# A change to a kernel

A Trainium2 kernel in raw Bass. Each change is traced through the code before it is run; then its result is given, and at the end why.

## The inputs

From the reference program:

~~~python
D_MODEL = 1024
BATCH = 1
SEQ = 256
DEPTH = 2
GRID_W = 64
CTX_LEN = 256
ROPE_THETA = 10000.0
NORM_EPS = 1e-6
SUBLN_EPS = 1e-5
LN_EPS = 1e-5
Q_BLOCK = 128
A_GROUPS = 8
A_WIDTH = D_MODEL // 2
A_GROUP_DIM = A_WIDTH // A_GROUPS
A_CHUNK = 128
B_HEADS = 4
B_HEAD_DIM = 64
B_V_DIM = 2 * B_HEAD_DIM
B_WIDTH = B_HEADS * B_V_DIM
B_QK = B_HEADS * 2 * B_HEAD_DIM
EVEN_IN = 3 * A_WIDTH + 2 * B_QK + 2 * B_WIDTH
EVEN_MIX = A_WIDTH + B_WIDTH
EVEN_SPLITS = (A_WIDTH, 2 * A_WIDTH, 3 * A_WIDTH, 3 * A_WIDTH + B_QK,
               3 * A_WIDTH + 2 * B_QK, 3 * A_WIDTH + 2 * B_QK + B_WIDTH)
C_HEADS = 8
C_NOPE = 128
C_ROPE = 64
C_V = 128
C_Q_RANK = 256
C_KV_RANK = 128
C_WIDTH = C_HEADS * C_V
ODD_IN = C_Q_RANK + C_KV_RANK + C_ROPE + C_WIDTH
ODD_SPLITS = (C_Q_RANK, C_Q_RANK + C_KV_RANK, C_Q_RANK + C_KV_RANK + C_ROPE)
N_EVEN = (DEPTH + 1) // 2
N_ODD = DEPTH // 2
F32 = jnp.float32
HEAD_DIM = 64
HEADS_A = 8
HEADS_B = 8
HEADS_C = 8
WIDTH = HEADS_A * HEAD_DIM
def setup_inputs(seed=0):
    out = dict(first_inputs(seed))
    for name, value in second_inputs(seed + 1).items():
        if name != "x":
            out[name + "_2"] = value
    return out
def setup_inputs(seed=0):
    import zlib
    import numpy as np
    out = dict(_drawn_inputs(seed))
    spreads = {}
    factors = {'norm_w': 8.0,
     'ada_b': 5.768,
     'a_bs': 8.0,
     'a_ln_w': 8.0,
     'a_ln_b': 8.0,
     'b_lq1': 8.0,
     'b_lk1': 4.053,
     'b_lq2': 189.136,
     'b_lk2': 8.0,
     'b_subln_w': 8.0,
     'c_q_norm_w': 8.0,
     'c_wq_b': 2.697,
     'c_kv_norm_w': 8.0,
     'final_w': 2.702,
     'norm_gain_2': 4.118,
     'forget_bias_2': 2.866}
    for name, (base, spread) in spreads.items():
        noise = np.random.default_rng([zlib.crc32(name.encode()), seed]).standard_normal(out[name].shape)
        drawn = base * np.exp(spread * noise) if base else spread * noise
        out[name] = __import__('jax').numpy.asarray(drawn.astype(out[name].dtype))
    for name, factor in factors.items():
        out[name] = (out[name] * factor).astype(out[name].dtype)
    return out
~~~

## The kernel

This version passes the check below. Parts that the changes do not touch are left out, as marked.

~~~python
from contextlib import ExitStack
import numpy as np
import concourse.bass as bass
import concourse.mybir as mybir
F32 = mybir.dt.float32
F32R = mybir.dt.float32r
I32 = mybir.dt.int32
ALU = mybir.AluOpType
ACT = mybir.ActivationFunctionType
AX_X = mybir.AxisListType.X
P = 128
D = 1024
KT = D // P
SEQ = 256
TOK = 512
LAT, CTX = slice(0, SEQ), slice(SEQ, TOK)
NORMED, EARLY = (LAT, CTX), (CTX, LAT)
GRID_W = 64
NORM_EPS = 1e-6
# ... lines 20 to 27 left out
QK_SCALE = 0.125
# ... lines 29 to 33 left out
MERGE0 = MISC0 + N_SMALL
IDX_SCALE = float(HEADS) ** -0.5 * float(HEAD_DIM) ** -0.5
TOPK = 64
LAYERS_2 = 2
MASKED = -1e30
# ... lines 39 to 46 stand in the diff
NTRIP = 12
def constants():
    pos = np.arange(SEQ)
    half = B_HEAD_DIM // 2
    inv = np.float32(10000.0) ** (-np.arange(0, half, 2, dtype=np.float32) / np.float32(half))
    row = (pos // GRID_W).astype(np.float32)[:, None] * inv[None, :]
    col = (pos % GRID_W).astype(np.float32)[:, None] * inv[None, :]
# ... lines 54 to 88 left out
    for half in range(2):
# ... lines 90 to 95 left out
    last = {"av": "act", "au": "act", "bv": "act", "bq": "act", "bk": "act", "az": "dve", "bz": "dve", "eout": "dve",
            "ckv": "act", "kr": "act", "cq": "act", "cz": "dve", "oout": "dve",
            "qi": "act", "q": "act", "k": "act", "g": "dve", "out": "dve"}
# ... lines 99 to 117 left out
C0, C1, C2 = len(L0_CHUNKS), len(L1_CHUNKS), len(B2_CHUNKS)
B1_CHUNKS = L0_CHUNKS + L1_CHUNKS
CB = C0 + C1
NADA = 3 * KT
# ... lines 122 to 126 left out
RB = CB
# ... lines 128 to 137 left out
G2_OF = {(k, i): g for g, (k, i, e, c) in enumerate(G2)}
# ... lines 139 to 173 left out
MIX_ORDER = [i for s in sorted(L0_SPLITS) for i in L0_SPLITS[s]]
# ... lines 175 to 181 left out
HALVED = 5
# ... lines 183 to 190 left out
FEW_SLOT, LOG_SLOT, ROWS_SLOT, DECAY_SLOT = 9, 18, 20, 21
NORM_SLOT = {1: (0, 1), 2: (2, 3, 4), 3: (5, 6, 7)}
X_SLOT = {52 + k: k for k in range(KT)}
DECAY_ROWS = (0, 64, 96)
# ... lines 195 to 200 stand in the diff
ROPE_ORDER = [name for _, name in ROPE_ORDER]
def rope_number(pair):
    return ROPE_ORDER.index(("k", pair))
def rope_free(pair):
# ... lines 205 to 240 left out
TB, NT2 = len(TR1), len(TR2)
# ... lines 242 to 248 left out
def weight_source(t, name, i, layer=None):
    def cols(w, c0, n):
        return w.rearrange("(k p) m -> p k m", p=P)[:, :, c0:c0 + n]
# ... lines 252 to 263 left out
    if name == "cz":
        return cols(ow, C_Q_RANK + C_KV_RANK + C_ROPE + P * i, P)
    if name == "wkv":
        return cols(t["c_wkv_b"][0], WEL * i, WEL)
    if name == "wq":
        return cols(t["c_wq_b"][0], 2 * C_QH * i, 2 * C_QH)
    if name == "oout":
        return cols(t["odd_w_out"][0], P * i, P)
# ... lines 272 to 277 stand in the diff
    if name == "qi":
        return cols(w, IDX0 + P * i, P)
    if name == "misc":
        return cols(w, MISC0, N_SMALL)
    if name == "merge":
        b, half, j = i
        return cols(w, MERGE0 + BRANCH_ORDER[b] * D + 512 * half, 512)[:, 2 * j:2 * j + 2, :]
# ... lines 285 to 299 left out
def build_program(nc, t, out):
    with ExitStack() as ctx:
# ... lines 302 to 305 left out
        def sem(name):
            return ctx.enter_context(nc.semaphore(name))
# ... lines 308 to 311 left out
        x_t = sb("x_t", [P, KT, TOK])
        h_hi, h_lo = sb("h_hi", [P, KT, TOK], F32R), sb("h_lo", [P, KT, TOK], F32R)
        raw = sb("raw", [P, NRAW, WEL])
        w_hi, w_lo = sb("w_hi", [P, NSPLIT, WEL], F32R), sb("w_lo", [P, NSPLIT, WEL], F32R)
        work = sb("work", [P, 12288])
        const = sb("const", [P, K_END])
        ones = sb("ones", [P, P])
        vec = sb("vec", [P, V_END])
# ... lines 320 to 322 left out
        scr = sb("scr", [P, 2, TOK])
# ... lines 324 to 334 left out
        col = sb("col", [P, 4, 4])
        gain2_0 = sb("gain2_0", [P, KT])
        small = sb("small", [P, 64])
# ... lines 338 to 340 left out
        ident = const[:, K_ID:K_ID + P]
# ... lines 342 to 390 left out
        qi_h, ki_h = x_t[:, 0:4, CTX], x_t[:, 4, CTX]
        g_hi = m_hi[:, 0:NTRIP * SEQ].rearrange("p (t n) -> p t n", t=NTRIP)
        g_lo = m_lo[:, 0:NTRIP * SEQ].rearrange("p (t n) -> p t n", t=NTRIP)
        fbias = sb("fbias", [P, LAYERS_2, HEADS])
        pick = sb("pick", [P, HEADS], F32R)
        decays = [h_hi[:, 0, EARLY[lay]] for lay in range(LAYERS_2)]
        misc_raw = prob[:, :, :].rearrange("p a (k m) -> p (a k) m", m=P)[:, :, 0:N_SMALL]
# ... lines 398 to 404 stand in the diff
        vec_in, ident_in, const_in, ws_in, ln_in, lam_in, misc_in, stored = (
            sem("vec_in"), sem("ident_in"), sem("const_in"), sem("ws_in"), sem("ln_in"), sem("lam_in"),
            sem("misc_in"), sem("stored"))
        ones_set, eps_set, lam_set = sem("ones_set"), sem("eps_set"), sem("lam_set")
# ... lines 409 to 413 left out
        hi_done, lo_done = sem("hi_done"), sem("lo_done")
        proj_done, half_done = sem("proj_done"), sem("half_done")
        freed = {"act": sem("freed_act"), "dve": sem("freed_dve")}
        tr_done, tr_free = sem("tr_done"), sem("tr_free")
        sq_done, sq_added = sem("sq_done"), sem("sq_added")
        x_squared = sem("x_squared")
        stat_mm, col_set, rs_set = sem("stat_mm"), sem("col_set"), sem("rs_set")
# ... lines 421 to 444 left out
        decay_set = sem("decay_set")
        is_done, is_relu, is_acc = sem("is_done"), sem("is_relu"), sem("is_acc")
        sc2_done, neg_set, exp2_set, prob2_set, pv2_done, o2_set = (
            sem("sc2_done"), sem("neg_set"), sem("exp2_set"), sem("prob2_set"), sem("pv2_done"), sem("o2_set"))
# ... lines 449 to 456 stand in the diff
        def layer_gain(lay, k):
            c = V_GAIN2 + KT * lay + k
            return vec[:, c:c + 1] if lay else gain2_0[:, k:k + 1]
        def square_sums(s, nt):
            return sc[:, 1, 0:nt] if s in (2, 3) else ac[:, 0:nt]
        def token_tile(cols, n):
            return slice(cols.start + P * n, cols.start + P * n + P)
        def merge_turned(lay, half, n):
# ... lines 465 to 472 stand in the diff
            if r >= RB:
                return B2_CHUNKS[(r - RB) % C2][0]
            return B1_CHUNKS[r][0]
        def source_at(r):
            if r >= RB:
                return weight_source(t, *B2_CHUNKS[(r - RB) % C2], (r - RB) // C2)
            return weight_source(t, *B1_CHUNKS[r])
        vec_sources = ((V_C, t["c"].rearrange("a (k p) -> (a k) p", p=P)),
                       (V_CCTX, t["c_ctx"].rearrange("(k p) -> k p", p=P)),
                       (V_NORM, t["norm_w"].rearrange("l (k p) -> (l k) p", p=P)),
# ... lines 483 to 489 stand in the diff
        def ada_bank(n):
            if n >= ADA_FIRST:
                return bank(G1_OF[("ada", n)]), bank(G1_OF[("adat", n)])
            place = (sc[:, 1, :], ac[:, :])[n % 2]
            return place, place
        def sums_ready(n):
            return (ada_summed, n + 1) if n < ADA_FIRST else (proj_done, G1_OF[("ada", n)] + 1)
# ... lines 497 to 500 left out
        def group_bank_free(eng, g, lay):
            groups, free = (G1, FREE1) if lay is None else (G2, FREE2)
            if g >= NBANK:
                who = groups[g - NBANK][2]
                base = 0 if lay is None else FREED1[who] + lay * FREED2[who]
                eng.wait_ge(freed[who], base + free[g - NBANK])
        def proj_ready(eng, g, lay):
            eng.wait_ge(proj_done, (g if lay is None else GB + lay * NG2 + g) + 1)
        def freed_at(g, lay):
            groups, free = (G1, FREE1) if lay is None else (G2, FREE2)
            who = groups[g][2]
            return freed[who], (0 if lay is None else FREED1[who] + lay * FREED2[who]) + free[g]
        def weights_used(eng, r):
# ... lines 514 to 519 stand in the diff
            else:
                eng.wait_ge(proj_done, LAST_GROUP[before] + 1)
        def split_slot(r):
            return w_hi[:, r % NSPLIT, :], w_lo[:, r % NSPLIT, :]
        def split_views(r):
            name = chunk_at(r)
            kt, cols = (KT, P) if name == "kr" else chunk_shape(name)
# ... lines 527 to 542 left out
        def flat_len(r):
            kt, cols = chunk_shape(chunk_at(r))
            return kt * cols
        @block.sync
        def _(sp):
            sp.dma_start(const[:, K_ID:K_ID + P], t["consts"][:, K_ID:K_ID + P]).then_inc(ident_in, 16)
            for n in range(2):
                sp.dma_start(x_tok[:, n, :], t["x"][0, P * n:P * n + P, :]).then_inc(x_in[n], 16)
                sp.dma_start(x_tok[:, 2 + n, :], t["ctx"][0, P * n:P * n + P, :]).then_inc(x_in[2 + n], 16)
            def load_raw(r):
                if r >= NRAW:
                    sp.wait_ge(lo_done, r - NRAW + 1)
                src = source_at(r)
                dst = raw[:, r % NRAW, 0:flat_len(r)].rearrange("p (k m) -> p k m", k=src.shape[1])
                sp.dma_start(dst, src).then_inc(landed[r % NRAW], 16)
            def load_ada(n):
                if n >= NADA_RAW:
                    sp.wait_ge(*sums_ready(n - NADA_RAW))
# ... lines 561 to 569 left out
            load_raw(0)
            load_raw(1)
            load_ada(2)
            load_raw(2)
            for n in range(3, ADA_FIRST):
# ... lines 575 to 580 stand in the diff
                    for a, b in ((0, K_ID), (K_ID + P, K_END)):
                        sp.dma_start(const[:, a:b], t["consts"][:, a:b]).then_inc(const_in, 16)
                    for j, name in enumerate(("b_lq1", "b_lk1", "b_lq2", "b_lk2")):
                        sp.dma_start(lamt[:, j, :], t[name].broadcast_to([P, B_HEAD_DIM])).then_inc(lam_in, 16)
                    for lay in range(LAYERS_2):
                        sp.dma_start(fbias[:, lay, :], t["forget_bias_2"][lay:lay + 1].broadcast_to([P, HEADS]))\
                            .then_inc(lam_in, 16)
                    sp.dma_start(lnw, t["a_ln_w"].broadcast_to([P, A_WIDTH])).then_inc(ln_in, 16)
                    sp.dma_start(lnb, t["a_ln_b"].broadcast_to([P, A_WIDTH])).then_inc(ln_in, 16)
                    by_half = t["a_bs"][0].rearrange("(m e) q -> e m q", e=2)
                    for e in range(2):
# ... lines 592 to 601 stand in the diff
            pool.memset(cond32[:], 0.0).then_inc(cond_zero, 1)
            pool.memset(ones[:], 1.0).then_inc(ones_set, 1)
            pool.memset(eps_rms[:], NORM_EPS).then_inc(eps_set, 1)
            pool.memset(eps_ln[:], LN_EPS).then_inc(eps_set, 1)
            pool.wait_ge(tr_done, TB)
# ... lines 607 to 611 left out
        def _(act):
            steps = [0]
            def after(ins):
                steps[0] += 1
                ins.then_inc(act_step, 1)
                act.wait_ge(act_step, steps[0])
            def split_hi(r):
                if r >= RB + LAYERS_2 * C2:
                    return
                act.wait_ge(landed[r % NRAW], 16 * (r // NRAW + 1))
                if r >= NSPLIT:
                    weights_used(act, r)
                for src, hi, _ in split_pieces(r):
                    last = nc.scalar.activation(hi, src, ACT.Copy)
                last.then_inc(hi_done, 1)
# ... lines 627 to 630 left out
            def norm_hi(u, k, cols, shift):
                act.wait_ge(n_tmp, u + 1)
                if shift is None:
                    nc.scalar.activation(h_hi[:, k, cols], ntmp[:, u % 4, :], ACT.Copy).then_inc(n_hi, 1)
# ... lines 635 to 637 left out
            def turned(use, dst, src):
                act.wait_ge(tr_done, use + 1)
                nc.scalar.activation(dst, src, ACT.Copy).then_inc(tr_free, 1)
            def early_h_hi(lay, k):
                if k == 0 and lay == 0:
                    act.wait_ge(gain_set, 1)
                nc.scalar.activation(h_hi[:, k, EARLY[lay]], x_t[:, k, LAT], ACT.Copy, scale=layer_gain(lay, k))\
                    .then_inc(early_hi, 1)
# ... lines 646 to 718 left out
            def l0_evacuate(c):
# ... lines 720 to 729 left out
                elif kind in ("bq", "bk"):
                    n = 2 * i + (kind == "bk")
                    scale = QK_SCALE if kind == "bq" else 1.0
# ... lines 733 to 741 left out
            def l0_exp(u):
                nk = TOK if u % 4 < 2 else SEQ
                for a in range(2):
# ... lines 745 to 748 left out
                    nc.scalar.activation(expd[:, a, 0:nk], sc[:, a, 0:nk], ACT.Exp, bias=small[:, n % 8:n % 8 + 1],
                                         accum_out=small[:, 8 + n % 8:9 + n % 8]).then_inc(exp_set, 1)
# ... lines 751 to 801 left out
            for m in range(KT + 1):
                if m >= 1:
                    cols = slice(0, TOK) if m <= HALVED else LAT
# ... lines 805 to 861 left out
            for s in range(L1_IN + L1_DRAIN):
# ... lines 863 to 890 left out
                if s in L1_PAIR:
                    for u in (2 * L1_PAIR[s], 2 * L1_PAIR[s] + 1):
# ... lines 893 to 895 left out
                        nc.scalar.activation(expd[:, u % 2, :], sc[:, u % 2, :], ACT.Exp, bias=small[:, n % 8:n % 8 + 1],
                                             accum_out=small[:, 8 + n % 8:9 + n % 8]).then_inc(exp_set, 1)
            for m in range(KT + 1):
                if 1 <= m < KT:
                    split_hi(C0 + L1_IN + m + AHEAD)
                if m >= 1:
# ... lines 902 to 904 left out
                    nc.scalar.activation(scr[:, (m - 1) % 2, SEQ:TOK], x_t[:, m - 1, LAT], ACT.Square,
                                         scale=vec[:, V_FINAL + m - 1:V_FINAL + m]).then_inc(sq_done, 1)
                if m == MISC_M:
                    misc_split_hi(0)
            for lay in range(LAYERS_2):
                def h_evacuate(c):
                    for kind, i, _ in chunk_groups(*B2_CHUNKS[c]):
# ... lines 912 to 918 left out
                        elif kind in ("q", "k"):
                            scale = QK_SCALE if kind == "q" else 1.0
                            if BRANCH_ORDER[i // 4] == FORGET:
                                dst = q_h if kind == "q" else k_h
                                nc.scalar.activation(dst[:, i % NQK, :], src, ACT.Copy, scale=scale).then_inc(freed["act"], 1)
                            else:
                                h_rope_input(rope_free(i), kind == "k", scale, src)
                        elif kind == "v":
                            b, n = i
                            if b:
                                act.wait_ge(pv2_done, lay * NTRIP + 4 * b)
                            nc.scalar.activation(v_h[:, n, :], bank(g), ACT.Copy).then_inc(freed["act"], 1)
                        elif kind == "g":
                            if i >= 2:
                                act.wait_ge(*freed_at(G2_OF[("g", i - 2)], lay))
                            if i < 2:
                                act.wait_ge(is_acc, lay * 16 + (12 if i == 0 else 16))
                            nc.scalar.activation(tanh[:, i % 2, 0:SEQ], src, ACT.Tanh, scale=0.5).then_inc(tanh_set, 1)
                        elif kind == "merge":
                            b, half, n = i
                            q = 3 * half + b
                            if q >= 2:
                                act.wait_ge(*freed_at(G2_OF[("y", ((q - 2) % 3, (q - 2) // 3, n))], lay))
                            nc.scalar.activation(gate_h[:, gate_slot(b, half, n), :], bank(g), ACT.Tanh, scale=0.5)\
                                .then_inc(freed["act"], 1)
                def h_rope_input(n, place, scale, src):
                    act.wait_ge(rope_out, ROPES1 + lay * ROPES2 + n)
                    nc.scalar.activation(rope[:, int(place), :], src, ACT.Copy, scale=scale).then_inc(freed["act"], 1)
                def h_turned(use):
# ... lines 948 to 954 left out
                    elif kind == "mt":
                        _, tiles, hi, _ = merge_turned(lay, *i)
                        act.wait_ge(tr_done, at + 1)
                        nc.scalar.activation(hi, tiles, ACT.Copy, scale=0.5).then_inc(tr_free, 1)
                    else:
                        if i >= 2:
                            act.wait_ge(pv2_done, lay * NTRIP + i // 2)
                        turned(at, prob_t[:, i % 2, 0:384], src[:, 0:384])
                split_hi(pos(0, lay) + AHEAD)
                act.wait_ge(misc_mm, lay + 1)
                act.wait_ge(rope_out, ROPES1 + lay * ROPES2)
                nc.scalar.activation(misc_sb, ac[few_rows, 0:SEQ], ACT.Copy).then_inc(misc_set, 1)
                nc.scalar.activation(ki_h[0:HEAD_DIM, :], ac[0:HEAD_DIM, 0:SEQ], ACT.Copy)
# ... lines 968 to 973 stand in the diff
                    t = VALUE_SLOT.get(s - 1)
                    if t is not None:
                        act.wait_ge(pv2_done, lay * NTRIP + t + 1)
                        nc.scalar.activation(o_h[:, t, :], ac[:, SEQ * (t % 2):SEQ * (t % 2) + SEQ], ACT.Copy).then_inc(o2_set, 1)
                    if s >= 2 and s - 2 < C2 and s <= B2_IN + 1 and B2_CHUNKS[s - 2][0] == "g":
                        i = B2_CHUNKS[s - 2][1]
                        act.wait_ge(og_set, lay * NTRIP + i + 1)
                        nc.scalar.activation(g_hi[:, i, :], ntmp[:, 2 * (i % 2) + 1, :], ACT.Copy).then_inc(g_hi_set, 1)
# ... lines 982 to 987 left out
                    if s == LOG_SLOT:
# ... lines 989 to 991 left out
                        nc.scalar.activation(lfa, lfa, ACT.Ln, bias=ones[:, 0:1]).then_inc(fe_set, 1)
# ... lines 993 to 995 left out
                    if s in IDX_SLOT:
                        m = IDX_SLOT[s]
                        act.wait_ge(is_done, lay * (HEADS // 2) + m + 1)
                        if m == 3:
                            act.wait_ge(*freed_at(G2_OF[("g", 0)], lay))
                        for n in (2 * m, 2 * m + 1):
                            if n >= 2:
                                act.wait_ge(is_acc, lay * 16 + 2 * (n - 1))
                            nc.scalar.activation(relu[:, n % 2, :], sc[:, n % 2, 0:384], ACT.Relu).then_inc(is_relu, 1)
                    t = PAIR_SLOT.get(s)
                    if t is not None:
                        for u in (2 * t, 2 * t + 1):
                            if u >= 2:
                                act.wait_ge(tr_done, TB + lay * NT2 + TR2_OF[("p", u - 2)] + 1)
                            for i, (a, b) in enumerate(((0, 128), (128, 384))):
                                act.wait_ge(neg_set, lay * 48 + 2 * u + i + 1)
                                j = 2 * (u % 4) + i
                                nc.scalar.activation(expd[:, u % 2, a:b], neg_s[:, u % 2, a:b], ACT.Exp, scale=-1.0,
                                                     bias=small[:, j:j + 1], accum_out=small[:, 8 + j:9 + j])\
                                    .then_inc(exp2_set, 1)
                        for u in (2 * t, 2 * t + 1):
                            act.wait_ge(recip_set, lay * 24 + u + 1)
                            for i, (a, b) in enumerate(((0, 128), (128, 384))):
# ... lines 1019 to 1045 stand in the diff
            def after(ins):
                steps[0] += 1
                ins.then_inc(dve_step, 1)
                dve.wait_ge(dve_step, steps[0])
            def split_lo(r):
                if r >= RB + LAYERS_2 * C2:
                    return
                dve.wait_ge(hi_done, r + 1)
                for src, hi, lo in split_pieces(r):
                    last = nc.vector.tensor_tensor(lo, src, hi.bitcast(F32), ALU.subtract)
                last.then_inc(lo_done, 1)
            rotations = [0]
            def add_square(s, k, n):
                dve.wait_ge(sq_done, KT * (s - 1) + k + 1)
                if k in (0, KT - 1):
                    return
                if k == 1 and rotations[0]:
                    dve.wait_ge(rope_out, rotations[0])
                if k >= 2:
                    dve.wait_ge(sq_added, (KT - 2) * (s - 1) + k - 1)
                nc.vector.tensor_tensor(rs_t[:, 0:n], scr[:, 0, 0:n] if k == 1 else rs_t[:, 0:n], scr[:, k % 2, 0:n], ALU.add)\
                    .then_inc(sq_added, 1)
            def newton(y, term, v):
                after(nc.vector.scalar_tensor_tensor(term, y, -0.5, y, ALU.mult, ALU.mult))
                after(nc.vector.tensor_tensor(term, term, v, ALU.mult))
                return nc.vector.scalar_tensor_tensor(y, term, 1.5, y, ALU.add, ALU.mult)
# ... lines 1072 to 1086 left out
            def norm_rsqrt(s, nt):
                v, term, y = col[:, 0, 0:nt], col[:, 1, 0:nt], col[:, 2, 0:nt]
                if s:
                    dve.wait_ge(stat_mm, s)
# ... lines 1091 to 1093 left out
            def two_norms_rsqrt(s, nt):
                v, term, y = col[:, 0, 0:2 * nt], col[:, 1, 0:2 * nt], col[:, 2, 0:2 * nt]
# ... lines 1096 to 1147 left out
            def ada_finish(n):
                q = ADA_QUANTUM[n]
                layer, m0 = q // 12, 2 * (q % 12)
                dve.wait_ge(*sums_turned(n))
                col = V_ADAB + NADA * layer + m0
# ... lines 1153 to 1229 left out
            def product_lo(i):
                n = MIX_ORDER.index(i)
                dve.wait_ge(m_hi_set, n + 1)
                cols = slice(TOK * i, TOK * i + TOK)
                nc.vector.tensor_tensor(m_lo[:, cols], prod_e[:, n % NMIX, :], m_hi[:, cols].bitcast(F32), ALU.subtract)\
                    .then_inc(m_lo_set, 1)
            def head_rsqrt(j):
                dve.wait_ge(tr_free, TR1_OF[("hs", j)] + 1)
                v, term, y, sums = (lnst[:, r, :] for r in range(4))
# ... lines 1239 to 1328 left out
            def l1_tmp(v):
                k, half = norm_tile(1, v)
                cols, rows = ((LAT, sc[:, 0, LAT]), (CTX, ctx_rows))[half]
# ... lines 1332 to 1467 left out
            for lay in range(LAYERS_2):
                masks = (mask[:, P:SEQ], mask)
                def h_evacuate(c):
                    for kind, i, _ in chunk_groups(*B2_CHUNKS[c]):
# ... lines 1472 to 1484 left out
                        elif kind == "y":
# ... lines 1486 to 1493 left out
                            if b:
                                dve.wait_ge(*freed_at(g, lay))
                                add = nc.vector.tensor_tensor(acc_h[:, n, :], acc_h[:, n, :], dst, ALU.add)
# ... lines 1497 to 1522 left out
                def head_scores(u):
# ... lines 1524 to 1527 left out
                    for i, (a, b) in enumerate(tile_cols):
                        bias = sel[:, a:b] if branch == SELECT else masks[i]
                        col = 2 * (u % 4) + i
# ... lines 1531 to 1549 left out
                for s in range(B2_IN + B2_DRAIN):
# ... lines 1551 to 1581 left out
                    if s - 1 in MERGE_TURN:
                        for n in range(2):
                            use, tiles, hi, lo = merge_turned(lay, MERGE_TURN[s - 1], n)
                            dve.wait_ge(tr_free, use + 1)
                            nc.vector.scalar_tensor_tensor(lo, tiles, 0.5, hi.bitcast(F32), ALU.mult, ALU.subtract)\
                                .then_inc(mg_lo, 1)
# ... lines 1588 to 1598 left out
                    if s == FEW_SLOT:
                        dve.wait_ge(tr_free, TB + lay * NT2 + TR2_OF[("misc", 0)] + 1)
# ... lines 1601 to 1618 left out
                    if s == DECAY_SLOT + 1:
                        dve.wait_ge(tr_free, TB + lay * NT2 + TR2_OF[("cf", 0)] + 1)
# ... lines 1621 to 1627 left out
                    if s == MISC_SLOT and lay + 1 < LAYERS_2:
                        misc_split_lo(lay + 1)
                    if s in IDX_SLOT:
                        index_add(2 * IDX_SLOT[s])
                        index_add(2 * IDX_SLOT[s] + 1)
                    if s in TOPK_SLOTS:
# ... lines 1634 to 1640 stand in the diff
                        h_evacuate(B2_IN + m - 1)
                    if 2 <= m < KT:
# ... lines 1643 to 1660 stand in the diff
                if use >= 2:
                    pe.wait_ge(tr_free, use - 1)
            def products(dst, term, first, final):
                lh, ll, rh, rl = term
                nc.tensor.matmul(dst, lh, rh, start=first, stop=False)
                nc.tensor.matmul(dst, lh, rl, start=False, stop=False)
                return nc.tensor.matmul(dst, ll, rh, start=False, stop=final)
            def chunk_terms(kind, i, c, lay):
                wh, wl = split_views(pos(c, lay))
# ... lines 1670 to 1695 left out
            def project(c, lay=None, part=(0.0, 1.0), moving=None, order=range(KT)):
                chunks = B1_CHUNKS if lay is None else B2_CHUNKS
                of = G1_OF if lay is None else G2_OF
                if part[0] == 0:
                    pe.wait_ge(lo_done, pos(c, lay) + 1)
                for kind, i, _ in chunk_groups(*chunks[c]):
                    g = of[(kind, i)]
                    terms, n = chunk_terms(kind, i, c, lay)
                    kt = len(terms)
                    k0, k1 = int(part[0] * kt), int(part[1] * kt)
                    if k0 == 0:
                        group_bank_free(pe, g, lay)
                    for n_k in range(k0, k1):
                        k = order[n_k]
                        if moving is not None:
                            pe.wait_ge(moving[0], moving[1](k))
                        last = products(bank(g)[:, 0:n], terms[k], n_k == 0, n_k == kt - 1)
                    if k1 == kt:
                        last.then_inc(proj_done, 1)
            def project_tokens(c, lay):
                kind, (*out_cols, j) = B2_CHUNKS[c]
                b = out_cols[0]
                wh, wl = split_views(pos(c, lay))
# ... lines 1719 to 1722 left out
                for n in range(2):
# ... lines 1724 to 1726 left out
                    for e in range(2):
# ... lines 1728 to 1730 left out
                        else:
                            tok = token_tile(NORMED[lay], n)
                            rows = h_hi[:, k, tok], h_lo[:, k, tok]
                        last = products(bank(g), (*rows, wh[:, e, :], wl[:, e, :]), k == 0, k == kt - 1)
                    if k == kt - 1:
                        last.then_inc(proj_done, 1)
                if is_partial(*B2_CHUNKS[c]):
                    last.then_inc(half_done, 1)
            def condition(n):
# ... lines 1740 to 1749 left out
                last.then_inc(ada_summed if n < ADA_FIRST else proj_done, 1)
            def condition_turn(n):
# ... lines 1752 to 1756 left out
                last.then_inc(ada_turned if n < ADA_FIRST else proj_done, 1)
            def sum_squares(s, nt):
                pe.wait_ge(sq_added, (KT - 2) * s)
                sums = square_sums(s, nt)
                for i in range(nt):
                    nc.tensor.matmul(sums[:, i:i + 1], rs_t[:, P * i:P * i + P], ones[:, 0:1], start=(i == 0), stop=False)
                pe.wait_ge(sq_done, KT * s)
                for i in range(nt):
                    last = nc.tensor.matmul(sums[:, i:i + 1], scr[:, (KT - 1) % 2, P * i:P * i + P], ones[:, 0:1], start=False,
                                            stop=(i == nt - 1))
                last.then_inc(stat_mm, 1)
            def spread(s, nt):
                pe.wait_ge(col_set, s + 1)
                for i in range(nt):
                    last = nc.tensor.matmul(sc[:, 0, P * i:P * i + P], col[:, 2, i:i + 1].broadcast_to([P, P]), ident,
# ... lines 1772 to 1778 stand in the diff
                pe.wait_ge(x_in[n], 16)
            def held_part(pair, chunks):
                for c in chunks:
                    project(c, part=(2 * pair / KT, (2 * pair + 2) / KT), moving=(n_lo, lambda k: 2 * k + 2))
# ... lines 1783 to 1807 left out
            def l0_scores(u):
                h, i = u // 4, u % 4
                keys = slice(0, TOK) if i < 2 else CTX
                if i == 0:
                    pe.wait_ge(rope_out, 2 * h + 2)
                    pe.wait_ge(*freed_at(G1_OF[("bk", h)], None))
# ... lines 1814 to 1821 left out
            def turn_probs(use, ready, src, nk):
                pe.wait_ge(*ready)
# ... lines 1824 to 1913 left out
            early, ready = 7 / KT, (m_lo_set, lambda k: MIX_ORDER.index(k) + 1)
# ... lines 1915 to 1918 left out
            def half_project(m, cols, dst):
                wh, wl = split_views(pos(L0_IN + m, None))
# ... lines 1921 to 1978 left out
            for s in range(L1_IN):
# ... lines 1980 to 1983 left out
                if s < L1_IN:
                    name = L1_CHUNKS[s][0]
                    ready = None
                    if name == "ckv":
                        ready = (n_lo, lambda k: 3 * KT + k + 1)
                    elif name == "wkv":
                        ready = (lat_lo, lambda k: 2)
                    elif name == "wq":
                        ready = (lat_lo, lambda k: 1)
# ... lines 1993 to 2015 left out
                    elif s == 3:
                        project(C0 + s, part=(0.0, 0.75))
                        pe.wait_ge(ctx_col, 1)
                        for i in range(2):
                            last = nc.tensor.matmul(ctx_rows[:, P * i:P * i + P], col[:, 2, 2 + i:3 + i].broadcast_to([P, P]),
                                                    ident, start=True, stop=True)
# ... lines 2022 to 2043 left out
            for lay in range(LAYERS_2):
# ... lines 2045 to 2102 left out
                def turn_merged(half, n):
                    use = TR2_OF[("mt", (half, n))]
                    bank_t = turn2_bank(use)
                    if half:
                        pe.wait_ge(mg_lo, lay * 4 + n + 1)
                    pe.wait_ge(mg_set, lay * 4 + 2 * half + n + 1)
                    for m in range(4):
                        last = nc.tensor.transpose(bank_t[:, P * m:P * m + P], acc_h[:, n, P * m:P * m + P], ident)
                    last.then_inc(tr_done, 1)
                for s in range(B2_IN):
# ... lines 2113 to 2119 left out
                    ready = None
                    if (kind, i) == ("q", 0):
                        ready = (n_lo, lambda k: 4 * KT + lay * KT + k + 1)
# ... lines 2123 to 2126 left out
                    if s == 0:
                        bank_t = turn2_bank(TR2_OF[("misc", 0)])
                        pe.wait_ge(tr_free, TB + lay * NT2)
# ... lines 2130 to 2140 left out
                    if s - 1 in PAIR_SLOT:
                        for v in (2 * PAIR_SLOT[s - 1], 2 * PAIR_SLOT[s - 1] + 1):
                            bank_t = turn2_bank(TR2_OF[("p", v)])
                            pe.wait_ge(prob2_set, lay * 48 + 2 * v + 2)
                            for j in range(3):
                                last = nc.tensor.transpose(bank_t[:, P * j:P * j + P], expd[:, v % 2, P * j:P * j + P], ident)
                            last.then_inc(tr_done, 1)
                    if s in VALUE_SLOT:
                        pair_values(VALUE_SLOT[s])
# ... lines 2150 to 2164 stand in the diff
                project(B2_IN + 1, lay, part=(0.0, 0.5))
                turn_merged(1, 1)
                project(B2_IN + 2, lay, part=(0.0, 0.5))
# ... lines 2168 to 2182 stand in the diff
        'w_out_2', 'final_gain_2']
_OUTS = [((1, SEQ, D), 'float32')]
def kernel(**inputs):
    import numpy as _np
# ... lines 2187 to 2201 left out
~~~

## The check

Each version is built for the chip and then run in the instruction-level simulator with its race detector on. The run must end, and the outputs must be finite and agree with the reference within bounds. A version can fail by a data race, a semaphore race, a deadlock, NaN or inf, wrong values, a read of memory that it has not written, or a refusal by the build. The simulator fills memory that was never written with NaN and refuses most reads of bytes that still belong to an earlier tile.

## Change 1, to the kernel above

~~~diff
--- before.py
+++ after.py
@@ -39,8 +39,8 @@
 TAKEN = -3e38
 NRAW, NSPLIT, NBANK = 4, 3, 3
 WEL = 1024
-V_C, V_CCTX, V_NORM, V_ADAB, V_FINAL, V_GAIN2, V_FGAIN2, V_SUBLN, V_QN, V_KVN, V_END = (
-    0, 8, 16, 32, 80, 88, 104, 112, 113, 115, 116)
+V_C, V_CCTX, V_NORM, V_ADAB, V_FINAL, V_GAIN2, V_SUBLN, V_QN, V_KVN, V_END = (
+    0, 8, 16, 32, 80, 88, 104, 105, 107, 108)
 K_AXC, K_AXS, K_PRC, K_PRS, K_ID, K_MASK, K_CUM, K_END = 0, 256, 512, 768, 1024, 1152, 1408, 1664
 CAUSAL, FORGET, SELECT = 0, 2, 1
 BRANCH_ORDER = (CAUSAL, FORGET, SELECT)
@@ -195,6 +195,9 @@
 N_DECAY = 104
 B2_IN, B2_DRAIN = C2 - KT, 2
 MERGE_TURN = {B2_CHUNKS.index(("branch", (2, half, 1))) + (2, 1)[half]: half for half in range(2)}
+LAST = LAYERS_2 - 1
+RESIDUAL_SLOT = {60 + 2 * n: n for n in range(4)}
+GAIN_SLOT = 2 * C2 - 10
 ROPES1, ROPES2 = 2 * B_HEADS + 1 + 4, 1 + 2 + 8
 ROPE_ORDER = sorted([(KI_SLOT, "ki")] + [(s, ("qi", i)) for s, i in QI_SLOT.items()]
                     + [(s + 1, c) for s, c in enumerate(B2_CHUNKS) if c[0] == "k" and BRANCH_ORDER[c[1] // 4] != FORGET])
@@ -272,6 +275,8 @@
     if name == "branch":
         b, half, j = i
         return cols(t["w_branch_2"][layer, BRANCH_ORDER[b]], 512 * half, 512)[:, 2 * j:2 * j + 2, :]
+    if name == "out" and layer == LAST:
+        return cols(t["w_out_2"][layer], 512 * (i // 4), 512)[:, 2 * (i % 4):2 * (i % 4) + 2, :]
     if name == "out":
         return cols(t["w_out_2"][layer], P * i, P)
     w = t["w_in_2"][layer]
@@ -398,7 +403,8 @@
         misc_parts = [w[:, 3072:3072 + KT * N_SMALL].rearrange("p (k m) -> p k m", k=KT) for w in (m_hi, m_lo)]
         misc_split = [(misc_raw, *misc_parts)]
         y_tok = work[:, 0:2048].rearrange("p (i c) -> p i c", i=2)
-        y_cm = work[:, 2048:4096].rearrange("p (k n) -> p k n", k=KT)
+        last_gain = work[:, 3072:4096]
+        y_squares = small[:, 40:44]
         pj, sc, tr, ac = ps("pj", [P, NBANK, 512]), ps("sc", [P, 2, 512]), ps("tr", [P, 2, 512]), ps("ac", [P, 512])
         landed = [sem(f"landed{i}") for i in range(NRAW)]
         x_in = [sem(f"x_in{n}") for n in range(4)]
@@ -449,8 +455,9 @@
         recip_set = sem("recip_set")
         og_set, g_hi_set, g_lo_set = sem("og_set"), sem("g_hi_set"), sem("g_lo_set")
         mg_set, mg_lo = sem("mg_set"), sem("mg_lo")
-        y_gain, y_turned, y_act, y_dve = sem("y_gain"), sem("y_turned"), sem("y_act"), sem("y_dve")
-        last_mean, last_root = sem("last_mean"), sem("last_root")
+        x_turned, x_copied, gain_in, out_used = sem("x_turned"), sem("x_copied"), sem("gain_in"), sem("out_used")
+        y_sq, y_gained, y_act, y_dve = sem("y_sq"), sem("y_gained"), sem("y_act"), sem("y_dve")
+        last_mean, last_root, last_set = sem("last_mean"), sem("last_root"), sem("last_set")
         block = ctx.enter_context(nc.Block())
         def bank(g):
             return pj[:, g % NBANK, :]
@@ -465,8 +472,10 @@
             use = TB + lay * NT2 + TR2_OF[("mt", (half, n))]
             tiles = (slice(None), slice(4 * half, 4 * half + 4), token_tile(EARLY[lay], n))
             return use, tr[:, use % 2, :].rearrange("p (m q) -> p m q", m=4), h_hi[tiles], h_lo[tiles]
-        def y_bank(i, half):
-            return (tr, sc)[half][:, i, :]
+        def y_group(half, n):
+            return G2_OF[("out", 2 * half + n)]
+        def y_cols(half):
+            return slice(512 * half, 512 * half + 512)
         def pos(c, lay):
             return c if lay is None else RB + lay * C2 + c
         def chunk_at(r):
@@ -483,7 +492,6 @@
                        (V_ADAB, t["ada_b"].rearrange("l (k p) -> (l k) p", p=P)),
                        (V_FINAL, t["final_w"].rearrange("(k p) -> k p", p=P)),
                        (V_GAIN2, t["norm_gain_2"].rearrange("l (k p) -> (l k) p", p=P)),
-                       (V_FGAIN2, t["final_gain_2"].rearrange("(k p) -> k p", p=P)),
                        (V_SUBLN, t["b_subln_w"]),
                        (V_QN, t["c_q_norm_w"].rearrange("l (k p) -> (l k) p", p=P)),
                        (V_KVN, t["c_kv_norm_w"]))
@@ -514,6 +522,12 @@
             before = r - NSPLIT
             if L0_IN + HALVED <= before < L0_IN + KT:
                 eng.wait_ge(ctx_done, before - L0_IN - HALVED + 1)
+            elif before >= RB + LAST * C2 + B2_IN:
+                half, j = divmod(before - (RB + LAST * C2 + B2_IN), 4)
+                if j == 3:
+                    proj_ready(eng, y_group(half, 1), LAST)
+                else:
+                    eng.wait_ge(out_used, 3 * half + j + 1)
             elif before >= RB and is_partial(*B2_CHUNKS[(before - RB) % C2]):
                 lay, c = divmod(before - RB, C2)
                 eng.wait_ge(half_done, lay * len(PARTIALS) + PARTIALS.index(c) + 1)
@@ -575,6 +589,10 @@
                 load_ada(n)
             for r in range(3, RB + LAYERS_2 * C2):
                 load_raw(r)
+                if r == RB + GAIN_SLOT:
+                    sp.wait_ge(og_set, LAYERS_2 * NTRIP)
+                    sp.dma_start(last_gain, t["final_gain_2"][0:D].rearrange("(a d) -> a d", a=1).broadcast_to([P, D]))\
+                        .then_inc(gain_in, 16)
                 if r - 2 in ADA_OF_SLOT:
                     load_ada(ADA_OF_SLOT[r - 2])
                 if r == 6:
@@ -592,10 +610,9 @@
                         sp.dma_start(bias_s.rearrange("p (m q) -> p m q", m=4)[64 * e:64 * e + 64],
                                      by_half[e:e + 1].broadcast_to([64, 4, P])).then_inc(ln_in, 16)
                     sp.dma_start(ws_raw, t["a_ws"][0].rearrange("g p q -> p g q")).then_inc(ws_in, 16)
-            for i, half, ready in ((0, 0, y_dve), (0, 1, y_act), (1, 0, y_dve)):
+            for i, half, ready in ((0, 0, y_act), (0, 1, y_dve), (1, 1, y_dve)):
                 sp.wait_ge(ready, i + 1)
-                sp.dma_start(out[0, P * i:P * i + P, 512 * half:512 * half + 512],
-                             y_tok[:, i, 512 * half:512 * half + 512]).then_inc(stored, 16)
+                sp.dma_start(out[0, P * i:P * i + P, y_cols(half)], y_tok[:, i, y_cols(half)]).then_inc(stored, 16)
             sp.wait_ge(stored, 64)
         @block.gpsimd
         def _(pool):
@@ -968,6 +985,10 @@
                 nc.scalar.activation(ki_h[HEAD_DIM:P, :], ac[0:HEAD_DIM, 0:SEQ], ACT.Copy).then_inc(misc_set, 1)
                 n_turn2 = 0
                 for s in range(B2_IN + B2_DRAIN):
+                    if lay == LAST and s - 1 in RESIDUAL_SLOT:
+                        n = RESIDUAL_SLOT[s - 1]
+                        act.wait_ge(x_turned, n + 1)
+                        nc.scalar.activation(y_tok[:, n % 2, y_cols(n // 2)], sc[:, n % 2, :], ACT.Copy).then_inc(x_copied, 1)
                     while n_turn2 < NT2 and TURNS2[n_turn2][0] == s - 1:
                         h_turned(n_turn2)
                         n_turn2 += 1
@@ -1019,27 +1040,37 @@
                                 j = 16 + 2 * (u % 4) + i
                                 nc.scalar.activation(expd[:, u % 2, a:b], expd[:, u % 2, a:b], ACT.Copy, scale=small[:, j:j + 1])\
                                     .then_inc(prob2_set, 1)
-                for m in range(KT + 1):
+                for m in range(KT + 1 if lay < LAST else 0):
                     if 1 <= m < KT:
                         split_hi(pos(B2_IN + m, lay) + AHEAD)
                     if m >= 1:
                         act.wait_ge(*freed_at(G2_OF[("out", m - 1)], lay))
-                        if lay + 1 < LAYERS_2:
-                            early_h_hi(lay + 1, m - 1)
+                        early_h_hi(lay + 1, m - 1)
                         square(3 + lay, m - 1, x_t[:, m - 1, LAT], SEQ).then_inc(sq_done, 1)
-                        if (lay, m) == (LAYERS_2 - 1, 2):
-                            nc.scalar.activation(small[:, 61:62], ones[:, 0:1], ACT.Sqrt)
-                        if lay == LAYERS_2 - 1:
-                            nc.scalar.activation(y_cm[:, m - 1, :], x_t[:, m - 1, LAT], ACT.Copy,
-                                                 scale=vec[:, V_FGAIN2 + m - 1:V_FGAIN2 + m]).then_inc(y_gain, 1)
-            act.wait_ge(last_mean, 1)
-            nc.scalar.activation(col[:, 3, 0:2], col[:, 0, 0:2], ACT.Sqrt).then_inc(last_root, 1)
-            act.wait_ge(y_turned, KT)
-            act.wait_ge(col_set, 3 + LAYERS_2)
-            for i in range(2):
-                nc.scalar.activation(y_tok[:, i, 512:1024], y_bank(i, 1), ACT.Copy, scale=col[:, 2, i:i + 1]).then_inc(y_act, 1)
+            def last_square(half, n):
+                act.wait_ge(*freed_at(y_group(half, n), LAST))
+                nc.scalar.activation(scr[:, n, :], y_tok[:, n, y_cols(half)], ACT.Square,
+                                     accum_out=y_squares[:, 2 * half + n:2 * half + n + 1]).then_inc(y_sq, 1)
+            def last_scale(n):
+                act.wait_ge(y_gained, n + 1)
+                act.wait_ge(last_set, n + 1)
+                nc.scalar.activation(y_tok[:, n, y_cols(0)], y_tok[:, n, y_cols(0)], ACT.Copy, scale=col[:, 2, n:n + 1])\
+                    .then_inc(y_act, 1)
+            split_hi(pos(B2_IN + 3, LAST))
+            nc.scalar.activation(small[:, 61:62], ones[:, 0:1], ACT.Sqrt)
+            split_hi(pos(B2_IN + 4, LAST))
+            last_square(0, 0)
+            split_hi(pos(B2_IN + 5, LAST))
+            split_hi(pos(B2_IN + 6, LAST))
+            last_square(0, 1)
+            split_hi(pos(B2_IN + 7, LAST))
+            for n in range(2):
+                last_square(1, n)
+                act.wait_ge(last_mean, n + 1)
+                nc.scalar.activation(col[:, 3, n:n + 1], col[:, 0, n:n + 1], ACT.Sqrt).then_inc(last_root, 1)
+                last_scale(n)
             act.wait_ge(y_act, 2)
-            nc.scalar.dma_start(out[0, P:2 * P, 512:1024], y_tok[:, 1, 512:1024]).then_inc(stored, 16)
+            nc.scalar.dma_start(out[0, P:2 * P, y_cols(0)], y_tok[:, 1, y_cols(0)]).then_inc(stored, 16)
         @block.vector
         def _(dve):
             steps = [0]
@@ -1634,7 +1665,7 @@
                         select_round(TOPK_SLOTS.index(s))
                     if s == TOPK_SLOTS[-1] + 1:
                         selection()
-                for m in range(KT + 1):
+                for m in range(KT + 1 if lay < LAST else 0):
                     if m == KT:
                         add_square(3 + lay, m - 2, SEQ)
                     if m >= 1:
@@ -1643,18 +1674,45 @@
                         add_square(3 + lay, m - 2, SEQ)
                     if 1 <= m < KT:
                         split_lo(pos(B2_IN + m, lay) + AHEAD)
-                    if m >= 1 and lay + 1 < LAYERS_2:
+                    if m >= 1:
                         early_h_lo(lay + 1, m - 1)
-                add_square(3 + lay, KT - 1, SEQ)
-            v, term, y, root = (col[:, r, 0:2] for r in range(4))
-            dve.wait_ge(stat_mm, 2 + LAYERS_2)
-            nc.vector.tensor_scalar(v, square_sums(2 + LAYERS_2, 2), 1.0 / D, NORM_EPS, ALU.mult, ALU.add).then_inc(last_mean, 1)
-            dve.wait_ge(last_root, 1)
-            after(nc.vector.reciprocal(y, root))
-            newton(y, term, v).then_inc(col_set, 1)
-            dve.wait_ge(col_set, 3 + LAYERS_2)
-            for i in range(2):
-                nc.vector.tensor_scalar(y_tok[:, i, 0:512], y_bank(i, 0), col[:, 2, i:i + 1], None, ALU.mult).then_inc(y_dve, 1)
+                if lay < LAST:
+                    add_square(3 + lay, KT - 1, SEQ)
+            def last_residual(half, n):
+                if (half, n) == (0, 0):
+                    dve.wait_ge(x_copied, 4)
+                g = y_group(half, n)
+                proj_ready(dve, g, LAST)
+                nc.vector.tensor_tensor(y_tok[:, n, y_cols(half)], bank(g), y_tok[:, n, y_cols(half)], ALU.add)\
+                    .then_inc(freed["dve"], 1)
+            def last_gained(n):
+                dve.wait_ge(y_sq, n + 1)
+                part = nc.vector.tensor_scalar(col[:, 1, 2 + n:3 + n], y_squares[:, n:n + 1], 1.0 / D, NORM_EPS, ALU.mult, ALU.add)
+                after(part)
+                nc.vector.tensor_tensor(y_tok[:, n, y_cols(0)], y_tok[:, n, y_cols(0)], last_gain[:, y_cols(0)], ALU.mult)\
+                    .then_inc(y_gained, 1)
+            split_lo(pos(B2_IN + 3, LAST))
+            split_lo(pos(B2_IN + 4, LAST))
+            last_residual(0, 0)
+            split_lo(pos(B2_IN + 5, LAST))
+            last_residual(0, 1)
+            split_lo(pos(B2_IN + 6, LAST))
+            dve.wait_ge(gain_in, 16)
+            last_gained(0)
+            split_lo(pos(B2_IN + 7, LAST))
+            last_gained(1)
+            for n in range(2):
+                v, term, y, root = (col[:, r, n:n + 1] for r in range(4))
+                last_residual(1, n)
+                dve.wait_ge(y_sq, 2 + n + 1)
+                nc.vector.scalar_tensor_tensor(v, y_squares[:, 2 + n:3 + n], 1.0 / D, col[:, 1, 2 + n:3 + n], ALU.mult, ALU.add)\
+                    .then_inc(last_mean, 1)
+                dve.wait_ge(last_root, n + 1)
+                after(nc.vector.reciprocal(y, root))
+                newton(y, term, v).then_inc(last_set, 1)
+                dve.wait_ge(last_set, n + 1)
+                nc.vector.scalar_tensor_tensor(y_tok[:, n, y_cols(1)], y_tok[:, n, y_cols(1)], y, last_gain[:, y_cols(1)],
+                                               ALU.mult, ALU.mult).then_inc(y_dve, 1)
         @block.tensor
         def _(pe):
             def turn_bank(use):
@@ -1772,7 +1830,7 @@
                                             start=True, stop=True)
                 last.then_inc(rs_set, 1)
             pe.wait_ge(ident_in, 16)
-            pe.wait_ge(vec_in, 16 * 10)
+            pe.wait_ge(vec_in, 16 * 9)
             nc.tensor.transpose(tr[:, 0, 0:V_END], vec_rows[0:V_END, :], const[0:V_END, K_ID:K_ID + V_END]).then_inc(tr_done, 1)
             pe.wait_ge(ones_set, 1)
             for n in range(4):
@@ -2150,15 +2208,18 @@
                     if s in MERGE_TURN:
                         for n in range(2):
                             turn_merged(MERGE_TURN[s], n)
-                def turn_output(k):
-                    pe.wait_ge(y_gain, k + 1)
-                    if k == 0:
-                        pe.wait_ge(tr_free, TB + LAYERS_2 * NT2)
-                        pe.wait_ge(neg_set, LAYERS_2 * 48)
-                    for i in range(2):
-                        last = nc.tensor.transpose(y_bank(i, k // 4)[:, P * (k % 4):P * (k % 4) + P],
-                                                   y_cm[:, k, P * i:P * i + P], ident)
-                    last.then_inc(y_turned, 1)
+                    if lay == LAST and s in RESIDUAL_SLOT:
+                        n = RESIDUAL_SLOT[s]
+                        if n == 0:
+                            pe.wait_ge(neg_set, LAYERS_2 * 48)
+                        if n >= 2:
+                            pe.wait_ge(x_copied, n - 1)
+                        for m in range(4):
+                            last = nc.tensor.transpose(sc[:, n % 2, P * m:P * m + P],
+                                                       x_t[:, 4 * (n // 2) + m, token_tile(LAT, n % 2)], ident)
+                        last.then_inc(x_turned, 1)
+                if lay == LAST:
+                    continue
                 merged = (mg_lo, lambda k: lay * 4 + 2 * (k // 4) + 2)
                 project(B2_IN, lay, part=(0.0, 0.5), moving=merged)
                 turn_merged(1, 0)
@@ -2168,15 +2229,34 @@
                 project(B2_IN, lay, part=(0.5, 1.0), moving=merged)
                 project(B2_IN + 1, lay, part=(0.5, 1.0))
                 project(B2_IN + 2, lay, part=(0.5, 1.0))
-                for m in range(2, KT):
-                    if m > 2:
-                        project(B2_IN + m, lay)
-                    if lay == LAYERS_2 - 1:
-                        turn_output(m - 2)
-                if lay == LAYERS_2 - 1:
-                    turn_output(KT - 2)
-                    sum_squares(3 + lay, 2)
-                    turn_output(KT - 1)
+                for m in range(3, KT):
+                    project(B2_IN + m, lay)
+            def last_products(half, j, n):
+                r = pos(B2_IN + 4 * half + j, LAST)
+                wh, wl = (w.rearrange("p (k m) -> p k m", k=2) for w in split_slot(r))
+                g = y_group(half, n)
+                pe.wait_ge(lo_done, r + 1)
+                if j == 0:
+                    group_bank_free(pe, g, LAST)
+                if half == 0 and j % 2 == 0:
+                    pe.wait_ge(mg_lo, LAST * 4 + j + n + 1)
+                tok = token_tile(EARLY[LAST], n)
+                for e in range(2):
+                    k = 2 * j + e
+                    last = products(bank(g), (h_hi[:, k, tok], h_lo[:, k, tok], wh[:, e, :], wl[:, e, :]), k == 0, k == KT - 1)
+                if j == 3:
+                    last.then_inc(proj_done, 1)
+                elif n == 1:
+                    last.then_inc(out_used, 1)
+            for half, in_pairs in ((0, ((0,), (1,), (2, 3))), (1, ((0,), (1, 2, 3)))):
+                for js in in_pairs:
+                    for n in range(2):
+                        for j in js:
+                            last_products(half, j, n)
+                    if (half, js) == (0, (0,)):
+                        turn_merged(1, 0)
+                    if (half, js) == (0, (1,)):
+                        turn_merged(1, 1)
 _INS = ['x', 'c', 'ctx', 'c_ctx', 'norm_w', 'ada_w', 'ada_b', 'even_w_in', 'a_ws', 'a_bs', 'a_ln_w', 'a_ln_b',
         'b_lq1', 'b_lk1', 'b_lq2', 'b_lk2', 'b_subln_w', 'even_w_out', 'odd_w_in', 'c_q_norm_w', 'c_wq_b',
         'c_kv_norm_w', 'c_wkv_b', 'odd_w_out', 'final_w', 'norm_gain_2', 'w_in_2', 'forget_bias_2', 'w_branch_2',
~~~

### Trace

1. Hunks in order.
- V_ offsets: FGAIN2 is dropped and V_END goes from 116 to 108.
- New LAST, RESIDUAL_SLOT {60:0, 62:1, 64:2, 66:3} and GAIN_SLOT.
- weight_source: the last layer's "out" is two row blocks by 512 columns.
- `last_gain` is work 3072:4096 and y_squares is small 40:44. y_cm goes.
- Semaphores are swapped. y_group and y_cols replace y_bank.
- weights_used gets an out branch. SP gets a gain DMA and reordered stores.
- ACT: residual copies out of sc, then a new tail. DVE: a new tail with residual, gain and root.
- PE: vec_in 9, transposes of x_t into sc, and last_products.

2. Vector table. Gains take 88..103, subln 104, QN 105..106, KVN 107, so V_END is 108. The sources are C, CCTX, NORM, ADAB, FINAL, GAIN2, SUBLN, QN, KVN: nine DMAs, matching `16 * 9`. The transpose uses V_END on both rows and identity. No printed line still names V_FGAIN2.

3. Weight shape. Source: 512 columns, row blocks 2j and 2j+1, hence [128, 2, 512] = 1024 elements. flat_len of "out" is 8*128 = 1024, and dst is rearranged with k = src.shape[1] = 2. last_products views the split slot with k=2. Chunk i=5 gives half 1, j=1, agreeing with `B2_IN + 4 * half + j`.

4. Do the matmuls compute out in token rows? lhsT is h_hi[:, k, tok] (128x128) and rhs is 512 columns, so the output is exactly one bank. Start is at k=0 and stop at k=7. EARLY[1] is LAT, the same tiles merge_turned fills. Two groups are open together, but in different banks, so a `first_mm` clear, which the Trainium skill confines to its own bank, harms neither.

5. Banks. The four groups finish as (0,0), (0,1), (1,0), (1,1), as proj_done numbering requires. Group (1,1) reuses the bank of (0,0) and waits through group_bank_free for that group's DVE free. last_residual increments freed["dve"] once per group, in group order. freed_at wants one per "out" if the left-out old evacuation did likewise.

6. Split slot reuse, NSPLIT=3. Could out_used be misnumbered?
- Half 0: j0,n1 gives 1; j1,n1 gives 2; in (2,3), n0 runs j2,j3 (proj_done), then n1 runs j2 (3) and j3 (proj_done).
- Half 1: j0 gives 4, j1 5, j2 6.
- weights_used wants 3*half+j+1, or y_group(half,1) for j=3. These agree.
- Chunks 5, 6, 7 must be resident together. Chunk 7 replaces 4, released by out_used 4, which is issued before the (1,2,3) pass.

7. Tail deadlock walk.
- ACT split_hi 3 needs out_used 1 and split_hi 4 needs 2. PE reaches both using chunks 0 and 1 as its only last "out" chunks, with mg_lo 5 and 6 among its waits.
- The turns of half 1 follow j0 and j1, in the old order relative to tr. j=2 waits mg_lo 7+n, which DVE gives in its slot loop before the tail.
- ACT last_square(0,0) needs DVE last_residual(0,0), which stands after split_lo 3 and 4; PE needs lo 3 for j=3. This advances.
- split_hi 5 wants out_used 3 and split_hi 6 wants group (0,1). DVE's residual(0,1) stands after split_lo 5, which hi 5 feeds.
- split_hi 7 wants out_used 4: lo 4 is done and bank (1,1) is free after residual(0,0). No cycle.
- The explicit splits start at B2_IN+3, which equals old m=1 if AHEAD is 2; its value is left out, and the old m range reaching `pos(0, lay) + AHEAD` is consistent with it.

8. Outputs and y_tok hazards. residual(0,0) waits x_copied 4. last_gained(n) rewrites half 0 after y_sq n+1, so ACT's read has ended; that same wait follows the freed increment, so DVE's own earlier write is complete. Second-half squares count y_sq 3 and 4, and DVE waits `2 + n + 1`. scr[:, n] is rewritten only after freed for half 1, which DVE issues after having waited y_sq 2.

9. Statistic. col[:,1,2+n] = sum0/D + eps, guarded by after(). v adds sum1/D. term uses col[:,1,n], distinct from columns 2 and 3. The root goes through last_mean and last_root; y is consumed after last_set on both engines. ACT scales half 0 (already gained), DVE multiplies half 1 by y and gain. The values match norm times gain.

10. Stores. SP: (0,0) at y_act 1, (0,1) at y_dve 1, (1,1) at y_dve 2. ACT stores (1,0) after y_act 2. Four DMAs give 64.

11. Residual transposes. n=0 waits neg_set 96, so every score read of sc has ended; n=2 waits x_copied 1 and n=3 waits 2, the copies out of the same banks. n=1's bank is covered by 96. Column 4*(n//2)+m and token n%2 match y_tok's target. Can PE at slot 60 block on a score issued later? PAIR_SLOT is left out; the slot must lie after the last pair's scores. No printed line contradicts it.

12. What lived in work 0:2048 when ACT copies at slot 61? The layout is left out. x_turned orders the copy behind all score matmuls and neg reads, which fits q_h and k_h as tenants; a gate or accumulator there would be corrupted. last_gain at 3072:4096 waits og_set 24, and columns 2048:3072 are deliberately avoided. No printed overlap.

13. Does the SP wait stall its own supplier? It stands after loading last-layer chunk C2-10+... with r = RB+2*C2-10, that is c = C2-10 = B2_IN-2. Chunks B2_IN-1 and later are withheld until og_set 24. Gating of triple 11 must precede branch (2,0,1), whose turn slot, index+2, lies inside the PE loop (half 1 is turned outside it), so its index is at most B2_IN-3. Gating there can run with chunks through B2_IN-2 if AHEAD lookahead reaches no further; tight, but not contradicted. The DMA's reader waits gain_in 16.

14. Legality. DVE reads one PSUM and one SBUF operand; ACT reads PSUM sc and writes SBUF; the broadcast DMA has a 1-D source viewed as [1, D]. All allowed.

15. Weighing: every printed count and handshake closes. The riskiest new access is ACT's early write of y_tok, closed as far as shown by `pe.wait_ge(neg_set, LAYERS_2 * 48)` and x_turned. What remains is the unseen work layout and slot tables. The forecast is a pass.

Verdict before the run: it passes the check (chance of passing: 78 in 100).

### Result

The version passed the check. It also gave the right result on a Trainium2 chip.

## Why change 1 passed

A near version deadlocked:

~~~text
DeadlockException: Deadlock detected!
simulate(): machine quiescent with 56 timeline(s) still parked — deadlock:
  core 0 I-13590: parked on SemWait { wait: SyncWait { sync_type: semaphore, id: 137, ant_name: Some("lo_done"), wait_mode: sem_ge_imm, wait_value: Some(254), wait_reg: None }, receive_overhead_ns: 29 }
  core 0 I-1360
~~~

From that version to this one:

~~~diff
--- before.py
+++ after.py
@@ -524,5 +524,9 @@
                 eng.wait_ge(ctx_done, before - L0_IN - HALVED + 1)
             elif before >= RB + LAST * C2 + B2_IN:
-                eng.wait_ge(out_used, before - (RB + LAST * C2 + B2_IN) + 1)
+                half, j = divmod(before - (RB + LAST * C2 + B2_IN), 4)
+                if j == 3:
+                    proj_ready(eng, y_group(half, 1), LAST)
+                else:
+                    eng.wait_ge(out_used, 3 * half + j + 1)
             elif before >= RB and is_partial(*B2_CHUNKS[(before - RB) % C2]):
                 lay, c = divmod(before - RB, C2)
~~~

The tightest place is reuse of three split slots by the eight last "out" chunks. `last_products` raises `out_used` only for `n == 1` with `j` other than 3, so six increments serve eight chunks. In half 1 the pass `(1, 2, 3)` finishes group n=0 first, so it needs chunks 5, 6 and 7 before chunk 5 is released.

Chunk 7 takes the slot of chunk 4. The passing code computes half 1, j 0 and waits for `3 * half + j + 1` = 4, the increment from chunk 4's n=1 product. That is issued before the long pass. Chunk 3 is released by `proj_ready` on group (0,1).

The near version waited for the index plus one. For chunk 4 that is 5, raised only by chunk 5's n=1 product. TensorE reaches it after the n=0 products of chunk 7, which wait for `lo_done`; `split_lo` of chunk 7 waits for `hi_done`, and that `split_hi` waits for `out_used` 5. The cycle follows from the code. The message shows a park on `lo_done` at 254, likely that last chunk's wait; it names neither the chunk nor the other waits. The rule is from the code: a slot's wait value must be met by increments that do not need the new contents.

The trace in hindsight. The forecast was right. Step 6 decided it: six increments, chunk 4 released by `out_used` 4 before the `(1, 2, 3)` pass, and step 7 put that into the engines' order. Step 7 guessed AHEAD as 2; steps 5, 11, 12 and 13 leaned on the left-out free counts, PAIR_SLOT, work layout and gating slots. The pass settles the handshake and layout doubts for the simulated run; the chip run gave the right result as well.

To carry over. When two output groups share weight chunks and some chunks signal a different semaphore, number the increments in issue order and check that each slot's wait is met before any product that needs the slot's next chunk.
